# A change to a kernel

A Trainium2 kernel in Tile. Each change is traced through the code before it is run; then its result is given, and at the end why.

## The inputs

From the reference program:

~~~python
D_MODEL = 1024
BATCH = 1
SEQ = 512
DEPTH = 2
HEAD_DIM = 64
A_GROUPS = ((128, 1), (512, 4), (2048, 16))
A_HEADS_PER_GROUP = 4
A_HEADS = A_HEADS_PER_GROUP * len(A_GROUPS)
A_WIDTH = A_HEADS * HEAD_DIM
B_HEADS = D_MODEL // HEAD_DIM
B_WIDTH = B_HEADS * HEAD_DIM
N_A = DEPTH // 2
N_B = DEPTH - N_A
D_FF = 2816
CONV_W = 3
ROPE_DIM = HEAD_DIM // 4
ROPE_THETA = 500000.0
BLK = 128
EPS = 1e-6
NEG = -1e30
kernel_name = "yoco_dilated_fox_convffn_trunk"
_drawn_inputs = setup_inputs
def setup_inputs(seed: int = 0) -> dict:
    key = jax.random.key(seed)
    ks = jax.random.split(key, 14)
    def nrm(k, shape, fan_in):
        return jax.random.normal(k, shape, jnp.float32) * fan_in ** -0.5
    return {
        "x": jax.random.normal(ks[0], (BATCH, SEQ, D_MODEL), jnp.float32),
        "norm_gains": 1.0 + 0.05 * jax.random.normal(ks[1], (DEPTH, 4, D_MODEL), jnp.float32),
        "w_qkv_a": nrm(ks[2], (N_A, D_MODEL, 3 * A_WIDTH), D_MODEL),
        "w_o_a": nrm(ks[3], (N_A, A_WIDTH, D_MODEL), A_WIDTH),
        "w_q_b": nrm(ks[4], (N_B, D_MODEL, B_WIDTH), D_MODEL),
        "w_o_b": nrm(ks[5], (N_B, B_WIDTH, D_MODEL), B_WIDTH),
        "kv_norm": 1.0 + 0.05 * jax.random.normal(ks[6], (D_MODEL,), jnp.float32),
        "w_kvf": nrm(ks[7], (D_MODEL, 2 * B_WIDTH + B_HEADS), D_MODEL),
        "b_f": 3.0 + 0.5 * jax.random.normal(ks[8], (B_HEADS,), jnp.float32),
        "w_up": nrm(ks[9], (DEPTH, D_MODEL, 2 * D_FF), D_MODEL),
        "conv_w": nrm(ks[10], (DEPTH, CONV_W, 2 * D_FF), CONV_W),
        "conv_b": 0.01 * jax.random.normal(ks[11], (DEPTH, 2 * D_FF), jnp.float32),
        "w_down": nrm(ks[12], (DEPTH, D_FF, D_MODEL), D_FF),
    }
def setup_inputs(seed=0):
    import zlib
    import numpy as np
    out = dict(_drawn_inputs(seed))
    spreads = {}
    factors = {'conv_b': 4.734}
    for name, (base, spread) in spreads.items():
        noise = np.random.default_rng([zlib.crc32(name.encode()), seed]).standard_normal(out[name].shape)
        drawn = base * np.exp(spread * noise) if base else spread * noise
        out[name] = __import__('jax').numpy.asarray(drawn.astype(out[name].dtype))
    for name, factor in factors.items():
        out[name] = (out[name] * factor).astype(out[name].dtype)
    return out
~~~

## The kernel

This version passes the check below. Parts that the changes do not touch are left out, as marked.

~~~python
from contextlib import ExitStack
import concourse.bass as bass
import concourse.tile as tile
from concourse import mybir
from concourse.masks import make_identity
from concourse._compat import with_exitstack
F32 = mybir.dt.float32
F32R = mybir.dt.float32r
BF16 = mybir.dt.bfloat16
AF = mybir.ActivationFunctionType
ALU = mybir.AluOpType
D = 1024
T = 512
NB = 4
KD = D // 128
HD = 64
DFF = 2816
NF = DFF // 128
EPS = 1e-6
# ... lines 20 to 26 stand in the diff
        self.ahead, self.ahead_dma = 4, 2
        self.raw, self.ready, self.half_done = {}, {}, []
        self.n_dma = self.n_split = self.n_get = 0
    def load(self, n):
        while self.n_dma < min(n, len(self.pieces)):
            raw = self.new_raw(self.n_dma)
            for dst, src in self.pieces[self.n_dma](raw):
                self.nc.sync.dma_start(dst, src)
            self.raw[self.n_dma] = raw
            self.n_dma += 1
    def high(self):
        if self.n_split < len(self.pieces):
            self.load(self.n_split + 1 + self.ahead_dma)
            raw, pair = self.raw.pop(self.n_split), self.new_pair()
            self.nc.scalar.copy(pair[:, 0], raw)
            self.half_done.append((raw, pair))
    def low(self):
        if self.half_done:
            raw, pair = self.half_done.pop()
            self.nc.vector.tensor_tensor(pair[:, 1], raw, pair[:, 0].bitcast(F32), ALU.subtract)
            self.ready[self.n_split] = (pair[:, 0], pair[:, 1])
            self.n_split += 1
    def take(self, k):
        self.load(self.n_split + k + self.ahead_dma)
        raws = [self.raw.pop(self.n_split + i) for i in range(k)]
        self.n_split += k
        return raws
    def high_added(self):
        self.load(self.n_split + 1 + self.ahead_dma)
        raw, pair = self.raw.pop(self.n_split), self.new_pair()
        self.nc.scalar.copy(pair[:, 0], raw)
        self.nc.scalar.activation(pair[:, 1], raw, AF.Copy, scale=-1.0)
        self.nc.gpsimd.dma_start(pair[:, 1], raw, accum_op=ALU.add)
        self.ready[self.n_split] = (pair[:, 0], pair[:, 1])
        self.n_split += 1
    def split(self, n):
        while self.n_split < min(n, len(self.pieces)):
            self.high()
            self.low()
    def get(self):
        self.n_get += 1
        self.split(self.n_get + self.ahead - 1)
        return self.ready.pop(self.n_get - 1)
@with_exitstack
def trunk_kernel(ctx, tc, x, norm_gains, w_qkv_a, w_o_a, w_q_b, w_o_b, kv_norm, w_kvf, b_f,
                 w_up, conv_w, conv_b, w_down, rope, out):
    nc = tc.nc
    act, dve, pool, pe, sp = nc.scalar, nc.vector, nc.gpsimd, nc.tensor, nc.sync
    cst = ctx.enter_context(tc.tile_pool(name="cst", bufs=1))
    p8 = ctx.enter_context(tc.tile_pool(name="p8", bufs=16))
# ... lines 77 to 80 left out
    def t8(shape, dt=F32, name="t8"):
        return p8.tile(shape, dt, tag="t8", name=name)
    def t4(shape, dt=F32, name="t4"):
        return p4.tile(shape, dt, tag="t4", name=name)
    def t2(shape, dt=F32, name="t2"):
        return p2.tile(shape, dt, tag="t2", name=name)
# ... lines 87 to 109 left out
        add(lambda raw, s=s: [(raw.rearrange("p (k c) -> p k c", k=2), cols(wqkv, 2 * s, 2, 1792, 512))])
    def add_rows(w, chunks):
        for kc in chunks:
            add(lambda raw, kc=kc: [(raw, w[kc * 128:(kc + 1) * 128, :])])
    def add_cols(w, c):
        add(lambda raw, c=c: [(raw.rearrange("p (k c) -> p k c", k=8), cols(w, 0, 8, c, 128))])
    dT = [tc.dram_tile([ND, 128, 2048], F32, name=f"dT{l}") for l in range(2)]
    def add_ffn(l):
        for c in range(NF):
            add_cols(w_up[l], c * 128)
            add_cols(w_up[l], DFF + c * 128)
        for j in range(ND):
# ... lines 122 to 129 stand in the diff
        for s in range(4):
            add(lambda raw, hf=hf, s=s: [(raw.rearrange("p (k c) -> p k c", k=2),
                                          cols(w_kvf, 2 * s, 2, 1024 + hf * 512, 512))])
            if hf == 1 and s == 0:
                add_cols(w_q_b[0], 0)
        if hf == 0:
# ... lines 136 to 139 left out
    add_rows(w_o_b[0], range(8))
    add_ffn(1)
    early = []
    def new_raw(n):
        if n >= 6:
            return t4([128, 1024], name="wraw")
        if n % 2 == 0:
            early.append(t8([128, 2, 1024], name="wearly"))
        return early[-1][:, n % 2]
    W = Weights(nc, new_raw, lambda: t8([128, 2, 1024], F32R, name="w"), pieces)
    ctx.enter_context(tc.manual_schedule())
    h = cst.tile([128, NB, D], F32, name="h")
    def load_x(b):
        sp.dma_start(h[:, b, :], xv[b * 128:(b + 1) * 128, :])
    def load_gain(src, name):
        t = t4([128, D], name=name)
        sp.dma_start(t, bass.AP(tensor=src.tensor, offset=src.offset, ap=[[0, 128], [1, D]]))
# ... lines 157 to 186 left out
    for part in range(2):
# ... lines 188 to 197 left out
    same = cst.tile([128, 4], F32, name="same")
# ... lines 199 to 203 left out
    def mm3(o, ah, al, bh, bl, first, last, shared=False):
        pe.matmul(o, ah, bh, start=first, stop=False, skip_group_check=shared)
        pe.matmul(o, ah, bl, start=False, stop=False, skip_group_check=shared)
        pe.matmul(o, al, bh, start=False, stop=last, skip_group_check=shared)
    def rstd_h(b):
        ss = small(1, "s1")
        junk = t2([128, D], BF16, name="junk")
# ... lines 211 to 216 left out
    H2 = (slice(0, 512), slice(512, 1024))
    def normed(b, r, gain):
        xn = t4([128, D], name="xn")
        for s, g in zip(H2, gain):
            dve.scalar_tensor_tensor(xn[:, s], h[:, b, s], r, g, ALU.mult, ALU.mult)
        return xn
    def by_half(gain):
        return [gain[:, s] for s in H2]
# ... lines 225 to 234 stand in the diff
            act.activation(junk[:, :s.stop - s.start], o, AF.Square, scale=1.0 / 32, accum_out=ss[:, n % 2:n % 2 + 1])
            if last:
                act.activation(sd, ss[:, n % 2:n % 2 + 1], AF.Sqrt, bias=v)
            elif n == 0:
                dve.tensor_scalar(v, ss[:, 0:1], EPS, None, ALU.add)
            else:
                dve.tensor_tensor(v, v, ss[:, n % 2:n % 2 + 1], ALU.add)
            dve.tensor_tensor(m[:, s], o, self.gain[:, s], ALU.mult)
        def add(self, b, parts=(slice(0, D),), done=None):
            _, m, sd, _ = self.st.pop(b)
            r = small(1, "rs")
            dve.reciprocal(r, sd)
            for s in parts:
                dve.scalar_tensor_tensor(h[:, b, s], m[:, s], r, h[:, b, s], ALU.mult, ALU.add)
                if done is not None:
                    done(s)
    def new_xT(name):
        hi = [t8([128, 4, T], F32R, name=f"{name}h{i}") for i in range(2)]
        lo = [t8([128, 4, T], F32R, name=f"{name}l{i}") for i in range(2)]
        return hi, lo
    def transpose_in(b, xn, xT):
        for i in range(2):
# ... lines 257 to 259 left out
            s = slice(b * 128, b * 128 + 128)
            hi, lo = xT[0][i], xT[1][i]
            act.copy(hi[:, :, s], pt)
            dve.tensor_tensor(lo[:, :, s], pt, hi[:, :, s].bitcast(F32), ALU.subtract)
    def xs(xT, kc, s):
        return xT[0][kc // 4][:, kc % 4, s], xT[1][kc // 4][:, kc % 4, s]
    def feat_mm(w, xT, o, s):
        wh, wl = (t.rearrange("p (k c) -> p k c", k=8) for t in w)
        for kc in range(KD):
            bh, bl = xs(xT, kc, s)
# ... lines 270 to 300 stand in the diff
            else:
                self.weight(n - 1)
                for b in range(NB):
                    if b == 2:
                        hook()
                    for kc in range(n):
# ... lines 307 to 337 stand in the diff
            self.r[b] = rstd_h(b)
            self.xn[b] = normed(b, self.r[b], by_half(self.gain_next))
        def transpose(self, b):
            if self.xT is None:
# ... lines 342 to 347 stand in the diff
        def norm(self, b):
            self.r[b] = rstd_h(b)
            self.xn[b] = xn = t4([128, D], name="xn")
            dve.tensor_scalar(xn, h[:, b, :], self.r[b], None, ALU.mult)
        def transpose(self, b):
            if self.xT is None:
                self.xT = new_xT(self.name)
                self.nT = [t8([128, 4, T], name=f"nT{i}") for i in range(2)]
            xn, s = self.xn.pop(b), slice(b * 128, b * 128 + 128)
            pts, xfs = [], []
            for i in range(2):
                pt = bank([128, 4, 128], name="xt_ps")
                for k in range(4):
                    pe.transpose(pt[:, k, :], xn[:, (4 * i + k) * 128:(4 * i + k + 1) * 128], ident)
                xf = t2([128, 4, 128], name="xf")
                dve.tensor_tensor(xf, pt, self.gains[:, 4 * i:4 * i + 4, None].to_broadcast([128, 4, 128]), ALU.mult)
                pts.append(pt)
                xfs.append(xf)
            for i, xf in enumerate(xfs):
                hi, lo = self.xT[0][i][:, :, s], self.xT[1][i][:, :, s]
                act.copy(hi, xf)
                dve.tensor_tensor(lo, xf, hi.bitcast(F32), ALU.subtract)
            for i, pt in enumerate(pts):
                act.copy(self.nT[i][:, :, s], pt)
        def second(self, xT, kc):
            n, g = self.nT[kc // 4][:, kc % 4, :], self.gains[:, 8 + kc:9 + kc]
            hi, lo = xs(xT, kc, ALL)
# ... lines 375 to 389 stand in the diff
                self.out(b)
    def first_products(bd, n):
        bd.norm(3)
        outs = [bank([128, T], name="first") for _ in range(n)]
        ws = []
        for i, o in enumerate(outs):
            ws.append(W.get())
            feat_mm(ws[i], bd.xT, o, LO)
            if i == 0:
                bd.transpose(2)
            if i == 2:
                bd.transpose(3)
        for w, o in zip(ws, outs):
            feat_mm(w, bd.xT, o, HI)
        return outs
    def load_conv(l):
        rows = t2([44, 4, 128], name="cv_rows")
        for j in range(3):
            sp.dma_start(rows[:, j, :], conv_w[l, j].rearrange("(c p) -> c p", p=128))
        sp.dma_start(rows[:, 3, :], conv_b[l].rearrange("(c p) -> c p", p=128))
# ... lines 410 to 417 left out
    def down_sums(pairs, place, queue, behind):
        live, n = [], len(pairs)
        for i in range(n + 1 + behind):
            if i < n:
                l, j = pairs[i]
                a, b = place()
                live.append((a, b))
                r = w_down[l][j * 256:j * 256 + 256, :].rearrange("(c p) d -> c p d", p=128)
                sp.dma_start(a, r[0])
                sp.dma_start(b[:, 0:512], r[1, :, 512:1024])
                sp.dma_start(b[:, 512:1024], r[1, :, 0:512])
            if 1 <= i <= n:
                a, b = live[i - 1]
                dve.tensor_tensor(a[:, 0:512], a[:, 512:1024], a[:, 0:512], ALU.subtract)
                dve.tensor_tensor(a[:, 512:1024], b[:, 0:512], a[:, 512:1024], ALU.subtract)
                dve.tensor_tensor(b[:, 0:512], b[:, 0:512], a[:, 0:512], ALU.subtract)
                dve.tensor_tensor(b[:, 512:1024], b[:, 512:1024], b[:, 0:512], ALU.subtract)
            i -= 1 + behind
            if i >= 0:
                l, j = pairs[i]
                for q, t in enumerate(live[i]):
                    queue.dma_start(dT[l][j, :, q * 1024:q * 1024 + 1024], t)
            yield
    def in_one():
        t = t8([128, 2, 1024], name="dsums")
        return t[:, 0], t[:, 1]
    def in_two():
# ... lines 445 to 466 stand in the diff
                ps = banks[s]
                act.activation(bb[:, s, :], ps, AF.Identity, bias=cp[:, 3, ch:ch + 1], scale=cp[:, 2, ch:ch + 1])
                dve.scalar_tensor_tensor(bb[:, s, 1:], ps[:, :T - 1], cp[:, 1, ch:ch + 1], bb[:, s, 1:],
                                         ALU.mult, ALU.add)
                dve.scalar_tensor_tensor(bb[:, s, 2:], ps[:, :T - 2], cp[:, 0, ch:ch + 1], bb[:, s, 2:],
                                         ALU.mult, ALU.add)
                if s == 0 and between is not None:
                    between()
            return bb
        gated = []
        def product():
            if gated:
                c, bb = gated.pop()
                if c - 1 in hc:
                    pool.dma_start(hD[c - 1], hc.pop(c - 1))
                hc[c] = t2([128, T], name="hc")
                dve.tensor_tensor(hc[c], bb[:, 0, :], bb[:, 1, :], ALU.mult)
        def glu(c, bb):
            act.activation(bb[:, 0, :], bb[:, 0, :], AF.Gelu_apprx_tanh)
            gated.append((c, bb))
        def post(c, banks, between=None):
            product()
            glu(c, taps(c, banks, between))
        xT = None
        XA, XB = [], []
        def sums_in():
            v = [t8([128, 4, T], name=f"xsum{i}") for i in range(2)]
# ... lines 494 to 509 left out
        def split_pair(pair, src, n=1024):
# ... lines 511 to 513 left out
        def seven_weights(c):
# ... lines 515 to 517 left out
            a11, a12, a21, a22 = r0[:, 0:512], r0[:, 512:1024], r1[:, 0:512], r1[:, 512:1024]
            act.copy(w[0][:, 0], r0)
            dve.tensor_tensor(sa[:, 0:512], a11, a21, ALU.subtract)
            dve.tensor_tensor(sb[:, 0:512], a21, a22, ALU.add)
            yield
            dve.tensor_tensor(sa[:, 512:1024], sb[:, 0:512], a11, ALU.subtract)
            act.copy(w[1][:, 0], sa)
            dve.tensor_tensor(sb[:, 512:1024], a12, sa[:, 512:1024], ALU.subtract)
            yield
            dve.tensor_tensor(w[1][:, 1], sa, w[1][:, 0].bitcast(F32), ALU.subtract)
            act.copy(w[2][:, 0], sb)
            yield
            dve.tensor_tensor(w[0][:, 1], r0, w[0][:, 0].bitcast(F32), ALU.subtract)
            act.copy(w[3][:, 0, 0:512], a22)
            yield
            dve.tensor_tensor(w[2][:, 1], sb, w[2][:, 0].bitcast(F32), ALU.subtract)
            yield
            dve.tensor_tensor(w[3][:, 1, 0:512], a22, w[3][:, 0, 0:512].bitcast(F32), ALU.subtract)
# ... lines 536 to 538 left out
        def plain_weights(c):
            for _ in range(2):
                if c < NF - 2:
                    W.high()
                    W.low()
                else:
                    W.high_added()
# ... lines 546 to 599 stand in the diff
                    db[key] = bank([128, 512], name="acc")
                product_of(db[key], ac, q, w, c, bp, j == 0)
        def combine_one(bp):
            a, b, c, d = db[bp, 0], db[bp, 1], db[bp + 2, 0], db[bp + 2, 1]
            p1, u, u3 = (t2([128, 512], name="dsum") for _ in range(3))
            act.copy(p1, a)
            dve.tensor_tensor(u, b, p1, ALU.add)
            dve.tensor_tensor(c, c, u, ALU.add)
# ... lines 608 to 623 stand in the diff
                    mul_one(j, bp)
            for j in range(1, ND - 2):
                if j > 1:
                    mul_one(j, 0)
                    mul_one(j, 1)
                if j + 3 < ND:
# ... lines 630 to 666 stand in the diff
        def up(w, o, kcs):
            wh, wl = (t.rearrange("p (k c) -> p k c", k=8) for t in w)
            for kc in kcs:
                bh, bl = xs(xT, kc, ALL)
                mm3(o, wh[:, kc, :], wl[:, kc, :], bh, bl, kc == 0, kc == KD - 1)
        base = W.n_get
        first = first_products(bd, 4)
        xT = bd.xT
        post(0, first[0:2])
        post(1, first[2:4])
        W.ahead = 1
        W.split(base + 8)
        extra = sums_in()
        begun = None
        before = None
        for c in range(2, NF):
            if c == NF - 4:
                pair_load(0)
            steps = weights(c + 2) if c + 2 < NF else iter(())
            banks = [bank([128, T], name="up") for _ in range(2)]
            if c in SEVEN:
                w = halves.pop(c)
                W.n_get += 2
                x11, x21, x22 = [(xT[0][i], xT[1][i], s) for i, s in ((0, LO), (1, LO), (1, HI))]
                o1, o2, o3, o4 = banks[0][:, LO], banks[0][:, HI], banks[1][:, LO], banks[1][:, HI]
                s1, s12, s17 = (t2([128, 256], name="csum") for _ in range(3))
# ... lines 693 to 698 left out
                bb = taps(*before)
# ... lines 700 to 713 left out
                next(steps, None)
                dve.tensor_tensor(o3, o3, s12, ALU.add)
                next(steps, None)
                dve.tensor_tensor(o2, o2, s1, ALU.add)
            else:
                for s in range(2):
                    if s == 0 and begun:
                        w, banks[0] = begun
                        up(*begun, range(4, KD))
                        begun = None
                    else:
                        up(W.get(), banks[s], range(KD))
                    if s == 0 and before:
                        post(*before, (lambda: pair_lows(0)) if c == NF - 1 else None)
                        if c >= NF - 2:
                            pair_highs(c - NF + 2)
                            pair_sums(c - NF + 3)
                    next(steps, None)
                    next(extra, None)
            run(steps)
            before = c, banks
            if c == NF - 3:
                pair_sums(0)
        post(*before, lambda: pair_lows(1))
        pair_highs(2)
        pair_sums(3)
# ... lines 740 to 749 stand in the diff
    xP = new_xT("xp")
    xn = {}
    def by_fourth(a, spec="p k (l r) -> p k r l"):
        return a.rearrange(spec, r=4)
    def reorder(*blocks):
        for i in range(2):
            for b in blocks:
                for part in range(2):
                    src = by_fourth(xT[part][i][:, :, b * 128:b * 128 + 128])
                    dst = xP[part][i].rearrange("p k (r l) -> p k r l", r=4)[:, :, :, b * 32:b * 32 + 32]
                    pool.tensor_copy(dst, src.bitcast(F32))
    def ax(g, b, kc):
        return xs(xP if g else xT, kc, slice(b * 128, b * 128 + 128))
    qks, qkT, PT, V = {}, {}, {}, {}
    def qk_post(g, b, o):
        if b == 0:
            qks[g] = t8([128, 4, 8, HD], name=f"qk{g}")
        qk = qks[g][:, b]
        act.copy(qk.rearrange("p a d -> p (a d)"), o)
        tu = t2([128, 2, 8, 16], name="tu")
# ... lines 770 to 786 left out
    def softmax(g, b, hd, s, mask, p):
        keep = st[:, g, b] if g else st0[:, b]
# ... lines 789 to 877 left out
    def combine(g, pr):
        t = ow.pop((g, pr))
        if pr == 0:
            OT[g] = t8([128, 2, 2, T], F32R, name=f"OT{g}")
        act.copy(OT[g][:, 0, pr, :], t)
        dve.tensor_tensor(OT[g][:, 1, pr, :], t, OT[g][:, 0, pr, :].bitcast(F32), ALU.subtract)
    def v_proj0(between):
        banks = []
        ws = [[t.rearrange("p (k c) -> p k c", k=4) for t in W.get()] for _ in range(2)]
        for b in range(4):
            if b % 2 == 0:
                banks.append(bank([128, 2, 256], name="v_ps"))
            for kc in range(KD):
                wh, wl = ws[kc // 4]
                ah, al = ax(0, b, kc)
                mm3(banks[b // 2][:, b % 2, :], ah, al, wh[:, kc % 4, :], wl[:, kc % 4, :],
                    kc == 0, kc == KD - 1)
            if b == 1:
                V[0] = t4([128, 4, 256], name="V0")
            if b % 2:
# ... lines 898 to 903 stand in the diff
    W.ahead = 1
    ws, qk_banks = {}, {}
    def norm0(b):
        xn[b] = normed(b, rstd_h(b), gain0)
    def transpose0(b):
        transpose_in(b, xn.pop(b), xT)
    def qk0(b, *pieces):
        if b not in qk_banks:
            qk_banks[b] = bank([128, T], name="qk_ps")
        for s in pieces:
            if s not in ws:
                ws[s] = [t.rearrange("p (k c) -> p k c", k=2) for t in W.get()]
            wh, wl = ws[s]
            for k in range(2):
                kc = 2 * s + k
                ah, al = ax(0, b, kc)
                mm3(qk_banks[b], ah, al, wh[:, k, :], wl[:, k, :], kc == 0, kc == KD - 1)
    norm0(0)
    W.split(1)
    transpose0(0)
    W.split(2)
# ... lines 925 to 927 left out
    W.split(3)
# ... lines 929 to 944 left out
    W.split(5)
    qk_post(0, 2, qk_banks[2])
    qk0(3, 0, 1, 2, 3)
    W.ahead = 4
    W.split(6)
    qk_post(0, 3, qk_banks[3])
    reorder(2, 3)
    def wide_proj(g, name, post, between):
        banks = [bank([128, T], name=name) for _ in range(4)]
        for s in range(4):
            w = W.get()
            wh, wl = (t.rearrange("p (k c) -> p k c", k=2) for t in w)
            for b in range(4):
                for k in range(2):
                    kc = 2 * s + k
                    ah, al = ax(g, b, kc)
                    mm3(banks[b], ah, al, wh[:, k, :], wl[:, k, :], kc == 0, kc == KD - 1)
                if s == 3:
# ... lines 963 to 976 stand in the diff
        [L(p_transpose, 0, 0)],
        [L(scores, 0, 2), L(scores, 0, 3), L(p_transpose, 0, 1)],
        [L(p_transpose, 0, 2)],
# ... lines 980 to 1018 left out
    bd = Boundary(load_gain(norm_gains[0, 1], "gain01"), load_gain(norm_gains[0, 2], "gain02"), "xb")
    Proj(6, 4, lambda kc: (OT[kc // 2][:, 0, kc % 2, :], OT[kc // 2][:, 1, kc % 2, :])).finish(bd, 4, late)
    bd2 = SharedBoundary(load_gain(norm_gains[0, 3], "gain03"), gcol, "xk")
# ... lines 1022 to 1027 left out
    dve.tensor_tensor(wfl, wf, wfh.bitcast(F32), ALU.subtract)
    bfc = sml.tile([16, 1], F32, tag="bfc", name="bfc", bufs=1)
    sp.dma_start(bfc, b_f.rearrange("(p o) -> p o", o=1))
    kst = {}
    def halves(hh):
        own = slice(64 * hh, 64 * hh + 64)
        return own, slice(64 - 64 * hh, 128 - 64 * hh)
    def keys(c):
        o = bank([128, T], name="k_ps")
        feat_mm(W.get(), bd2.xT, o, ALL)
        if c % 2 == 0:
            kst[c // 2] = t8([128, 4, T], F32R, name=f"kst{c // 2}")
        ts = [kst[(2 * c + hh) // 4][:, (2 * c + hh) % 4, :] for hh in range(2)]
        for hh in range(2):
            own, _ = halves(hh)
            act.copy(ts[hh][own], o[own])
        for hh in range(2):
            own, other = halves(hh)
            dve.tensor_tensor(ts[hh][other], o[own], ts[hh][own].bitcast(F32), ALU.subtract)
    Vt = {}
    def values(banks, w, s, blocks):
        for b in blocks:
            for k in range(2):
                kc = 2 * s + k
                ah, al = xs(bd2.xT, kc, slice(b * 128, b * 128 + 128))
                mm3(banks[b], ah, al, w[0][:, k, :], w[1][:, k, :], kc == 0, kc == KD - 1)
# ... lines 1054 to 1082 stand in the diff
        t = t4([128, 2, T], name="ck")
        s = cd[2 * j:2 * j + 2, :]
        sp.dma_start(t, bass.AP(tensor=s.tensor, offset=s.offset, ap=[[0, 128], [T, 2], [1, T]]))
        cks[j] = t
    qT = {}
    qps = {}
    def q_part(j, i):
        if j >= 8:
            return
        if i == 0:
            qps[j] = (bank([128, T], name="q_ps"), [t.rearrange("p (k c) -> p k c", k=8) for t in W.get()])
        o, (wh, wl) = qps[j]
        for kc in (2 * i, 2 * i + 1):
            bh, bl = xs(xTq, kc, ALL)
            mm3(o, wh[:, kc, :], wl[:, kc, :], bh, bl, kc == 0, kc == KD - 1)
    def q_high(j):
# ... lines 1099 to 1101 left out
        qT[j] = t = t8([128, 2, 2, T], F32R, name="qst")
        for hh in range(2):
            own, _ = halves(hh)
            act.copy(t[own, 0, hh], o[own])
    def q_low(j):
        if j >= 8:
            return
        o, t = qps.pop(j)[0], qT[j]
# ... lines 1110 to 1115 left out
    def gates():
        fo = bank([16, T], name="f_ps")
        for kc in range(KD):
            bh, bl = xs(bd2.xT, kc, ALL)
            mm3(fo, wfh[:, kc, :], wfl[:, kc, :], bh, bl, kc == 0, kc == KD - 1)
        z = t2([16, T], name="z")
        act.activation(z, fo, AF.Identity, bias=bfc)
        yield
        u = t2([16, T], name="u")
        e = t2([16, T], name="e")
# ... lines 1126 to 1130 left out
        dve.scalar_tensor_tensor(e, u, -1.0, e, ALU.add, ALU.subtract)
        dve.tensor_scalar(z, z, 0.0, None, ALU.min)
        lg = t2([16, T], name="lg")
# ... lines 1134 to 1137 left out
        dve.tensor_tensor(lg, lg, e, ALU.subtract)
        dve.tensor_tensor(z, z, lg, ALU.subtract)
        dve.memset(u, 1.0)
        yield
        dve.tensor_tensor_scan(c8, u, z, 0.0, ALU.mult, ALU.add)
        dve.tensor_scalar(c8, c8, 8.0, None, ALU.mult)
        yield
# ... lines 1145 to 1152 stand in the diff
            if kc % 4 == 0:
                for part, name in zip(xTq, ("xqh", "xql")):
                    part.append(t8([128, 4, T], F32R, name=f"{name}{kc // 4}"))
            bd2.second(xTq, kc)
        if 1 <= c <= 5:
            next(gate)
        if c in (0, 1):
            next(down1)
        if c == 6:
            sp.dma_start(cd, c8)
    cqp = bank([128, 4, 16], name="cq_ps")
    for b in range(4):
        pe.transpose(cqp[:, b, :], c8[:, b * 128:(b + 1) * 128], ident[:16, :16])
    cq = sml.tile([128, 4, 16], F32, tag="cq", name="cq", bufs=1)
    dve.tensor_copy(cq, cqp)
# ... lines 1168 to 1174 stand in the diff
            q_part(0, 1)
            load_ck(0)
        elif s == 1:
            q_part(0, 2)
# ... lines 1179 to 1182 left out
    for b in range(4):
        keep_values(1, b, banks[b])
    prob = {}
    bia = {}
    def f_bias(j, i):
        n = (i + 1) * 128
        bias = t4([128, 2, T], name="bias")
# ... lines 1190 to 1228 left out
    def f_transpose(j, i):
        p, _ = prob.pop((j, i))
# ... lines 1231 to 1263 left out
    po = Proj(8, 4, lambda kc: (OTb[kc // 2][:, 0, kc % 2, :], OTb[kc // 2][:, 1, kc % 2, :]))
    wo = W.n_get + 7
    fill = [(kc, b) for b in range(2) for kc in range(4)]
    W.ahead, W.ahead_dma = 1, 1
# ... lines 1268 to 1273 left out
    for n in range(N + 3):
        live = n < N
# ... lines 1276 to 1295 left out
        if n >= N + 3 - len(fill):
            po.both(*fill[n - N - 3 + len(fill)])
# ... lines 1298 to 1304 left out
        if live and (i == 1 if j < 6 else (j, i) >= (6, 1) and W.n_split < wo + 4):
            W.high()
    f_out_low(7)
# ... lines 1308 to 1314 stand in the diff
_OUTS = [((1, 512, 1024), "float32")]
def _rope_table():
    import numpy as np
# ... lines 1318 to 1324 left out
def kernel(**inputs):
# ... lines 1326 to 1336 left out
    for i, (shape, dtype) in enumerate(_OUTS):
# ... lines 1338 to 1343 left out
~~~

## The check

Each version is built for the chip and then run in the instruction-level simulator with its race detector on. The run must end, and the outputs must be finite and agree with the reference within bounds. A version can fail by a data race, a semaphore race, a deadlock, NaN or inf, wrong values, a read of memory that it has not written, or a refusal by the build. The simulator fills memory that was never written with NaN and refuses most reads of bytes that still belong to an earlier tile. Tile gives a tile its slot at its first write; tiles of one tag take their slots in the order in which the code first writes them, while other ready work may be reordered; a deadlock over slots is found when the kernel is built.

## Change 1, to the kernel above

~~~diff
--- before.py
+++ after.py
@@ -20,7 +20,8 @@
 NEG = -1e30
 BIG = 3.0e38
 SEVEN = range(6, 19, 2)
-ND = 8
+ND = NF // 2
+LAST = 4
 class Weights:
     def __init__(self, nc, new_raw, new_pair, pieces):
         self.nc, self.new_raw, self.new_pair, self.pieces = nc, new_raw, new_pair, pieces
@@ -122,8 +123,7 @@
             add(lambda raw, j=j: [(raw[:, 0:512], w_down[l][j * 256:j * 256 + 128, 0:512]),
                                   (raw[:, 512:1024], dT[l][j, :, 0:512])])
             add(lambda raw, j=j: [(raw, dT[l][j, :, 512:1536])])
-        plain = [*range(2 * ND, NF)]
-        add_rows(w_down[l], [*plain[:2], *range(1, 2 * ND, 2), *plain[2:]])
+        add_rows(w_down[l], range(1, NF, 2))
     add_rows(w_o_a[0], range(6))
     add_ffn(0)
     for hf in range(2):
@@ -225,10 +225,10 @@
     class Mix:
         def __init__(self, gain):
             self.gain, self.st = gain, {}
-        def half(self, b, hf, o):
-            if hf == 0:
+        def half(self, b, n, hf, o):
+            if n == 0:
                 self.st[b] = (small(2, "ss"), t4([128, D], name="mix"), small(1, "sd"), small(1, "vr"))
-            self.part(b, hf, o, H2[hf], hf == 1)
+            self.part(b, n, o, H2[hf], n == 1)
         def part(self, b, n, o, s, last):
             ss, m, sd, v = self.st[b]
             junk = t2([128, 512], BF16, name="junk")
@@ -270,31 +270,29 @@
             mm3(o[:, s], wh[:, kc, :], wl[:, kc, :], bh, bl, kc == 0, kc == KD - 1)
     ALL, LO, HI = slice(0, 512), slice(0, 256), slice(256, 512)
     class Proj:
-        def __init__(self, KC, R, get_act, begin=0, banks=None):
-            self.KC, self.R, self.get_act, self.begin = KC, R, get_act, begin
-            self.w, self.banks, self.done = {}, {} if banks is None else banks, set()
+        def __init__(self, KC, R, get_act):
+            self.KC, self.R, self.get_act = KC, R, get_act
+            self.w, self.banks, self.done = {}, {}, set()
         def weight(self, kc):
-            while self.begin + len(self.w) <= kc:
-                self.w[self.begin + len(self.w)] = W.get()
+            while len(self.w) <= kc:
+                self.w[len(self.w)] = W.get()
             return self.w[kc]
-        def step(self, kc, b, hf, part=slice(0, 512)):
+        def step(self, kc, b, hf):
             ah, al = self.get_act(kc)
             w = self.weight(kc)
             s = slice(b * 128, b * 128 + 128)
-            c = slice(hf * 512 + part.start, hf * 512 + part.stop)
             if kc == 0:
                 self.banks[b, hf] = bank([128, 512], name="acc")
-            mm3(self.banks[b, hf][:, part], ah[:, s], al[:, s], w[0][:, c], w[1][:, c],
-                kc == 0, kc == self.KC - 1, part.start > 0 or self.begin > 0)
+            mm3(self.banks[b, hf], ah[:, s], al[:, s], w[0][:, H2[hf]], w[1][:, H2[hf]], kc == 0, kc == self.KC - 1)
         def both(self, kc, b):
             if (kc, b) not in self.done:
                 self.done.add((kc, b))
                 for hf in range(2):
                     self.step(kc, b, hf)
-        def finish(self, bd, ahead, hook=None):
+        def finish(self, bd, ahead, hook=None, meanwhile=iter(())):
             n = self.KC - self.R
             if hook is None:
-                for kc in range(self.begin, n):
+                for kc in range(n):
                     for b in range(NB):
                         self.both(kc, b)
                     self.w[kc] = None
@@ -307,31 +305,28 @@
                         self.both(kc, b)
             for b in range(NB):
                 for hf in range(2):
-                    if bd.narrow == (b, hf):
-                        for q, part in enumerate((slice(0, 256), slice(256, 512))):
-                            for i in range(self.R):
-                                self.step(n + i, b, hf, part)
-                            bd.part(b, 1 + q, self.banks[b, hf][:, part], part)
-                        continue
                     for i in range(self.R):
                         if b == 0 and hf == 0:
                             W.ahead = ahead + self.R - i
                         self.step(n + i, b, hf)
-                    bd.half(b, hf, self.banks[b, hf])
+                    bd.half(b, hf, hf, self.banks[b, hf])
+                    next(meanwhile, None)
             W.ahead = 4
     class Boundary:
-        narrow = None
+        order = (0, 1, 2, 3)
+        narrow = False
         def __init__(self, gain_mix, gain_next, name):
             self.mix, self.gain_next, self.name = Mix(gain_mix), gain_next, name
             self.xn, self.r = {}, {}
             self.xT = None
-        def half(self, b, hf, o):
-            self.mix.half(b, hf, o)
-            if hf == 0:
-                if b >= 2:
-                    self.transpose(b - 2)
-                if b >= 1:
-                    self.norm(b - 1)
+        def half(self, i, n, hf, o):
+            b = self.order[i]
+            self.mix.half(b, n, hf, o)
+            if n == 0:
+                if i >= 2:
+                    self.transpose(self.order[i - 2])
+                if i >= 1:
+                    self.norm(self.order[i - 1])
             else:
                 self.mix.add(b)
         def norm(self, b):
@@ -342,6 +337,7 @@
                 self.xT = new_xT(self.name)
             transpose_in(b, self.xn.pop(b), self.xT)
     class SharedBoundary(Boundary):
+        order = (2, 3, 0, 1)
         def __init__(self, gain_mix, gains, name):
             super().__init__(gain_mix, None, name)
             self.gains = gains
@@ -375,15 +371,16 @@
             act.activation(hi, n, AF.Identity, scale=g)
             dve.scalar_tensor_tensor(lo, n, g, hi.bitcast(F32), ALU.mult, ALU.subtract)
     class Final:
-        narrow = (NB - 1, 1)
+        order = (2, 3, 0, 1)
+        narrow = True
         def __init__(self, gain_mix):
             self.mix = Mix(gain_mix)
         def out(self, b):
             self.mix.add(b, H2, lambda s: sp.dma_start(outv[b * 128:(b + 1) * 128, s], h[:, b, s]))
-        def half(self, b, hf, o):
-            self.mix.half(b, hf, o)
-            if hf:
-                self.out(b)
+        def half(self, i, n, hf, o):
+            self.mix.half(self.order[i], n, hf, o)
+            if n:
+                self.out(self.order[i])
         def part(self, b, n, o, s):
             self.mix.part(b, n, o, slice(512 + s.start, 512 + s.stop), n == 2)
             if n == 2:
@@ -445,22 +442,8 @@
         return [t4([128, 1024], name="dsums") for _ in range(2)]
     def ffn(l, bd, cp, nxt, ahead):
         hD = tc.dram_tile([NF, 128, T], F32, name="hD")
-        hraw, hs, hc = {}, {}, {}
-        def load_h(j):
-            if j < NF // 2:
-                hraw[j] = t4([128, 2, T], name="hraw")
-                sp.dma_start(hraw[j], hD[2 * j:2 * j + 2].rearrange("c p t -> p c t"))
-        def prep(j):
-            if j < NF // 2:
-                load_h(j + 1)
-                hs[j] = t = t8([128, 2, 2, T], F32R, name="hs")
-                src = hraw.pop(j)
-                act.copy(t[:, 0], src)
-                dve.tensor_tensor(t[:, 1], src, t[:, 0].bitcast(F32), ALU.subtract)
-        def get_act(kc):
-            if kc % 2 == 0 and kc // 2 + 1 not in hs:
-                prep(kc // 2 + 1)
-            return hs[kc // 2][:, 0, kc % 2], hs[kc // 2][:, 1, kc % 2]
+        sD = tc.dram_tile([ND, 128, 256], F32, name="sD")
+        hc = {}
         def taps(c, banks, between=None):
             bb = t4([128, 2, T], name="bb")
             for s, ch in ((0, c), (1, NF + c)):
@@ -546,54 +529,58 @@
                 yield
         def weights(c):
             return seven_weights(c) if c in SEVEN else plain_weights(c)
-        keep, one, two = {}, {}, {}
+        acts, one, two, raws, later2 = {}, {}, {}, {}, {}
         H = slice(0, 512), slice(512, 1024)
-        a11, s1_, s3_, s2_, a12, a22 = (slice(i * 256, i * 256 + 256) for i in range(6))
-        sums, t4r = {}, {}
+        a11, s1_, s3_, s2_ = (slice(i * 256, i * 256 + 256) for i in range(4))
         def pair_load(j):
             if j < ND:
-                keep[j] = k = t8([128, 1536], name="dkeep")
+                acts[j] = k = t8([128, 1024], name="dact")
                 sp.dma_start(k[:, 0:512], hD[2 * j])
-                sp.dma_start(k[:, 1024:1536], hD[2 * j + 1])
+                sp.dma_start(k[:, s2_], hD[2 * j + 1, :, 256:512])
         def pair_sums(j):
             pair_load(j + 1)
-            k = keep[j]
+            k = acts[j]
             dve.tensor_tensor(k[:, s3_], k[:, a11], k[:, s1_], ALU.subtract)
-            dve.tensor_tensor(k[:, s1_], k[:, s1_], k[:, a22], ALU.add)
+            dve.tensor_tensor(k[:, s1_], k[:, s1_], k[:, s2_], ALU.add)
             dve.tensor_tensor(k[:, s2_], k[:, s1_], k[:, a11], ALU.subtract)
+            pool.dma_start(sD[j], k[:, s2_])
         def pair_highs(j):
-            src = [*W.take(2), keep[j][:, 0:1024]]
+            raws[j] = [*W.take(2), acts.pop(j)]
             one[j] = [t8([128, 2, 1024], F32R, name="w") for _ in range(3)]
-            for w, r in zip(one[j], src):
+            for w, r in zip(one[j], raws[j]):
                 act.copy(w[:, 0], r)
-            sums[j] = src
         def pair_lows(j):
-            for w, r in zip(one[j], sums.pop(j)):
+            for w, r in zip(one[j], raws.pop(j)):
                 dve.tensor_tensor(w[:, 1], r, w[:, 0].bitcast(F32), ALU.subtract)
-        def load_t4(j):
+        def load_two(j):
             if j < ND:
-                t4r[j] = t2([128, 512], name="dt4")
-                sp.dma_start(t4r[j], dT[l][j, :, 1536:2048])
+                later2[j] = k, r4 = t4([128, 768], name="dact2"), t2([128, 512], name="dt4")
+                sp.dma_start(k[:, 0:256], sD[j])
+                sp.dma_start(k[:, 256:768], hD[2 * j + 1])
+                sp.dma_start(r4, dT[l][j, :, 1536:2048])
         def pair_two(j):
+            if j >= ND:
+                return
             r1, = W.take(1)
-            load_t4(j + 1)
-            k, r4 = keep.pop(j), t4r.pop(j)
-            w, ac = (t8([128, 2, 1024], F32R, name="w") for _ in range(2))
-            t4p = t4([128, 2, 512], F32R, name="wsum")
+            load_two(j + 1)
+            k, r4 = later2.pop(j)
+            w, ac = t8([128, 2, 1024], F32R, name="w"), t8([128, 2048], F32R, name="w")
+            t4l = t2([128, 512], F32R, name="dt4l")
             act.copy(w[:, 0], r1)
-            dve.tensor_tensor(k[:, s2_], k[:, a12], k[:, s2_], ALU.subtract)
-            act.copy(t4p[:, 0], r4)
-            act.copy(ac[:, 0, 0:768], k[:, 768:1536])
+            dve.tensor_tensor(k[:, 0:256], k[:, 256:512], k[:, 0:256], ALU.subtract)
+            act.copy(ac[:, 1536:2048], r4)
+            act.copy(ac[:, 0:768], k)
             dve.tensor_tensor(w[:, 1], r1, w[:, 0].bitcast(F32), ALU.subtract)
-            dve.tensor_tensor(t4p[:, 1], r4, t4p[:, 0].bitcast(F32), ALU.subtract)
-            dve.tensor_tensor(ac[:, 1, 0:768], k[:, 768:1536], ac[:, 0, 0:768].bitcast(F32), ALU.subtract)
-            two[j] = ac, w, t4p
+            dve.tensor_tensor(t4l, r4, ac[:, 1536:2048].bitcast(F32), ALU.subtract)
+            dve.tensor_tensor(ac[:, 768:1536], k, ac[:, 0:768].bitcast(F32), ALU.subtract)
+            av = ac[:, 0:1536].rearrange("p (s c) -> p s c", s=2)
+            two[j] = (av[:, 0], av[:, 1]), (w[:, 0], w[:, 1]), (ac[:, 1536:2048], t4l)
         db = {}
-        def product_of(o, ac, q, w, c, bp, first):
+        def product_of(o, a, q, w, c, bp, first=False):
             s = slice(q * 256 + bp * 128, q * 256 + bp * 128 + 128)
-            mm3(o, ac[:, 0, s], ac[:, 1, s], w[:, 0, c], w[:, 1, c], first, False, True)
+            mm3(o, a[0][:, s], a[1][:, s], w[0][:, c], w[1][:, c], first, False, True)
         def mul_one(j, bp):
-            wa, wb, ac = one[j]
+            wa, wb, ac = [(t[:, 0], t[:, 1]) for t in one[j]]
             for key, q, w, c in (((bp, 0), 0, wa, H[0]), ((bp, 1), 3, wb, H[1]),
                                  ((bp + 2, 0), 2, wb, H[0]), ((bp + 2, 1), 1, wa, H[1])):
                 if j == 0:
@@ -608,16 +595,19 @@
             act.copy(u3, c)
             dve.tensor_tensor(b, d, u, ALU.add)
             dve.tensor_tensor(d, d, u3, ALU.add)
+        def p_11(j, bp):
+            product_of(db[bp, 0], two[j][0], 1, two[j][1], H[0], bp)
+        def p_21(j, bp):
+            product_of(db[bp + 2, 0], two[j][0], 2, two[j][2], H[0], bp)
+        def p_12(j, bp, part=slice(0, 512)):
+            product_of(db[bp, 1][:, part], two[j][0], 0, two[j][1], slice(512 + part.start, 512 + part.stop), bp)
         def mul_two(j, bp):
-            ac, w, t4p = two[j]
-            product_of(db[bp, 0], ac, 1, w, H[0], bp, False)
-            product_of(db[bp + 2, 0], ac, 2, t4p, H[0], bp, False)
-            product_of(db[bp, 1], ac, 0, w, H[1], bp, False)
+            for p in (p_11, p_21, p_12):
+                p(j, bp)
         def run(steps):
             for _ in steps:
                 pass
-        def down_pairs(po):
-            n = 2 * ND
+        def down(nxt, ahead):
             pair_highs(3)
             for bp in range(2):
                 for j in range(2):
@@ -630,37 +620,49 @@
                     pair_sums(j + 3)
                     pair_lows(j + 2)
                     pair_highs(j + 3)
-                    if j + 3 == ND - 1:
-                        load_h(ND)
                 elif j + 3 == ND:
                     pair_lows(j + 2)
-                if j == ND - 3:
-                    W.high_added()
-            W.high_added()
-            prep(ND)
-            load_t4(0)
+                    load_two(0)
+            pair_two(0)
             for bp in range(2):
                 for j in (ND - 2, ND - 1):
                     mul_one(j, bp)
                 combine_one(bp)
+                pair_two(bp + 1)
             one.clear()
-            W.n_get += n
-            pair_two(0)
             for bp in range(2):
-                for kc in (n, n + 1):
-                    for b in (bp, bp + 2):
-                        po.both(kc, b)
-            pair_two(1)
-            for j in range(ND):
-                if j < ND - 2:
-                    pair_two(j + 2)
-                if j == ND - 1:
-                    W.n_get += ND
-                if j >= ND - 2:
-                    W.split(W.n_split + 2)
-                for bp in range(2):
+                for j in range(2):
                     mul_two(j, bp)
-                del two[j]
+            pair_two(3)
+            for j in range(2, ND - LAST):
+                mul_two(j, 0)
+                mul_two(j, 1)
+                two.pop(j)
+                pair_two(j + 2)
+            for j in range(ND - LAST + 2, ND):
+                pair_two(j)
+            W.n_get += 3 * ND
+            last = range(ND - LAST, ND)
+            for i, b in enumerate(nxt.order):
+                if ahead and i < 3:
+                    W.split(W.n_split + 1)
+                if b >= 2:
+                    nxt.half(i, 0, 1, db[b, 1])
+                    for j in last:
+                        p_21(j, b - 2)
+                    nxt.half(i, 1, 0, db[b, 0])
+                    continue
+                for j in last:
+                    p_11(j, b)
+                nxt.half(i, 0, 0, db[b, 0])
+                parts = (slice(0, 256), slice(256, 512)) if nxt.narrow and i == NB - 1 else (slice(0, 512),)
+                for q, part in enumerate(parts):
+                    for j in last:
+                        p_12(j, b, part)
+                    if len(parts) > 1:
+                        nxt.part(b, 1 + q, db[b, 1][:, part], part)
+                    else:
+                        nxt.half(i, 1, 1, db[b, 1])
         def half_mm(o, w, x, s, start):
             for k in range(4):
                 mm3(o, w[:, 0, k, :], w[:, 1, k, :], x[0][:, k, s], x[1][:, k, s], start and k == 0, k == 3, True)
@@ -740,10 +742,8 @@
         pair_lows(2)
         product()
         pool.dma_start(hD[NF - 1], hc.pop(NF - 1))
-        po = Proj(NF, 4, get_act, 2 * ND, db)
-        down_pairs(po)
+        down(nxt, ahead)
         W.ahead = 4
-        po.finish(nxt, ahead)
     st0 = sml.tile([128, 4, 8], F32, tag="st0", name="st0", bufs=1)
     st = sml.tile([128, 3, 4, 8], F32, tag="st", name="st", bufs=1)
     xT = new_xT("xa")
@@ -898,6 +898,7 @@
                 act.copy(V[0][:, b - 1:b + 1, :], banks[b // 2])
                 for f in between[b // 2]:
                     f()
+                next(down0)
     def later(f, *a):
         return lambda: f(*a)
     L = later
@@ -963,14 +964,14 @@
                     post(g, b, banks[b])
             for f in between[s]:
                 f()
-            next(down0, None)
+            next(down0)
     def v_post(g, b, o):
         if b == 0:
             for i in (1, 2):
                 V[i] = t4([128, 4, 256], name=f"V{i}")
         act.copy(V[1][:, b, :], o[:, 0:256])
         dve.tensor_copy(V[2][:, b, :], o[:, 256:512])
-    down0 = down_sums([(0, j) for j in range(ND)] + [(1, j) for j in range(10 - ND)], in_one, sp, 1)
+    down0 = down_sums([(0, j) for j in range(ND)] + [(1, 0)], in_one, sp, 1)
     v_proj0([[L(qk_transpose, 0, 0), L(qk_transpose, 0, 1)],
              [L(qk_transpose, 0, 2), L(qk_transpose, 0, 3), L(scores, 0, 0), L(scores, 0, 1)]])
     wide_proj(1, "qk_ps", qk_post, [
@@ -1054,29 +1055,33 @@
     def value_weight():
         return [t.rearrange("p (k c) -> p k c", k=2) for t in W.get()]
     def keep_values(hf, b, o):
-        if b == 0:
+        if hf not in Vt:
             Vt[hf] = t8([128, 4, 512], name=f"Vt{hf}")
         (act.copy if b % 2 else dve.tensor_copy)(Vt[hf][:, b, :], o)
-    bd2.norm(3)
+    down1 = down_sums([(1, j) for j in range(1, 8)], in_two, pool, 0)
+    first, second = bd2.order[:2], bd2.order[2:]
+    bd2.norm(second[1])
     banks = [bank([128, 512], name="v_ps") for _ in range(4)]
     wv = []
     W.ahead = 1
-    for sp_, blocks in ((0, (0, 1)), (2, (0, 1)), (0, (2,)), (2, (2,)), (0, (3,)), (2, (3,))):
+    for sp_, blocks in ((0, first), (2, first), (0, second[:1]), (2, second[:1]), (0, second[1:]), (2, second[1:])):
         if len(wv) < 4:
             wv += [value_weight(), value_weight()]
         for b in blocks:
             for s in (sp_, sp_ + 1):
                 values(banks, wv[s], s, (b,))
-            if (sp_, b) == (2, 0):
-                bd2.transpose(2)
-        if (sp_, blocks) == (0, (2,)):
-            bd2.transpose(3)
+            if (sp_, b) == (2, first[0]):
+                bd2.transpose(second[0])
+        if (sp_, blocks) == (0, second[:1]):
+            bd2.transpose(second[1])
             W.ahead = 3
-        if blocks[0] > 1:
+        if len(blocks) == 1:
             W.split(min(W.n_split + 1, W.n_get + W.ahead))
-        if sp_ == 2 and blocks[-1] > 1:
-            for bb in (blocks[0] - 2, blocks[0]):
+        if sp_ == 2 and len(blocks) == 1:
+            for bb in (first[second.index(blocks[0])], blocks[0]):
                 keep_values(0, bb, banks[bb])
+        if blocks == second[1:]:
+            next(down1)
     del wv
     cks = {}
     def load_ck(j):
@@ -1145,8 +1150,6 @@
     cd = tc.dram_tile([16, T], F32, name="cd")
     xTq = [], []
     gate = gates()
-    down1 = down_sums([(1, j) for j in range(10 - ND, ND)], in_two, pool, 0)
-    next(down1)
     for c in range(8):
         keys(c)
         for kc in range(2 * c, min(2 * c + 2, KD)):
@@ -1168,7 +1171,7 @@
     banks = [bank([128, 512], name="v_ps") for _ in range(4)]
     for s in range(4):
         values(banks, value_weight(), s, range(4))
-        next(down1, None)
+        next(down1)
         if s == 0:
             W.ahead = 2
             q_part(0, 0)
@@ -1308,7 +1311,7 @@
     W.ahead, W.ahead_dma = 4, 2
     cp = conv_columns(load_conv(1))
     bd = Boundary(load_gain(norm_gains[1, 1], "gain11"), load_gain(norm_gains[1, 2], "gain12"), "xc")
-    po.finish(bd, 4)
+    po.finish(bd, 4, meanwhile=down_sums([(1, j) for j in range(8, ND)], in_two, pool, 0))
     ffn(1, bd, cp, Final(load_gain(norm_gains[1, 3], "gain13")), 0)
 _INS = ["x", "norm_gains", "w_qkv_a", "w_o_a", "w_q_b", "w_o_b", "kv_norm", "w_kvf", "b_f",
         "w_up", "conv_w", "conv_b", "w_down"]
~~~

### Trace

1. The hunks, in order.
   - `ND` goes 8 → 11 and `LAST = 4` is new. `dT` now has 11 entries.
   - The plain rows become `range(1, NF, 2)`, 11 pieces.
   - `Mix.half` gains `n`. `Proj` loses `begin`, `banks` and `part`. `finish` gains `meanwhile`.
   - `Boundary.half` takes an index into `order`. `SharedBoundary` and `Final` use (2, 3, 0, 1).
   - `ffn` drops `hraw`/`hs` and gains DRAM `sD`.
   - `pair_load`, `pair_sums`, `pair_highs` and `pair_two` use tags t8, t4 and t2 anew. `down` replaces `down_pairs`.
   - `down0`, `down1` and the new `meanwhile` generator change lengths. The value loop follows `bd2.order`.

2. Does the weight stream line up? `add_ffn` adds 44 column pieces, then 2·11 = 22, then 11 rows, so 33 for the down product. `pair_highs` takes 2 for each of j = 0..10 (22). `pair_two` takes 1 for each of j = 0..10 (11). The order is all highs first, since `pair_highs(10)` runs at loop j = 7 and `pair_two(0)` follows the loop. `W.n_get += 3 * ND` adds 33. The stream agrees.

3. Do the bare `next(down0)` calls run out? There are 11 + 1 = 12 pairs with `behind` 1, so 14 yields. `v_proj0` makes 2 calls and each `wide_proj` makes 4. Three such projections give 14. Not every `wide_proj` call is printed, but the old count of 12 yields matches three.

4. `down1`: 7 pairs with `behind` 0 give 8 yields. The calls are 2 where `blocks == second[1:]`, 2 at c in (0, 1) and 4 in the value loop, 8 in all. `meanwhile` has 3 pairs, 4 yields and 8 calls with a default. The layer 1 pairs are 0, then 1..7, then 8..10, so each `dT[1]` entry is written before `ffn(1)` reads it.

5. Pair algebra. `acts[j]` holds a11 at 0:256, s1_ (a12) at 256:512, then s3_ and s2_. `s2_` is loaded with `hD[2j+1, :, 256:512]`, which is a22. s3 = a11 − a12, s1 = a12 + a22, s2 = s1 − a11. Old a21 sat at 1024:1280 and a22 at 1280:1536, the same values. `pair_two` reloads `sD[j]` into 0:256 and `hD[2j+1]` into 256:768, and it needs a12 − s2. The old code had `k[:, a12] - k[:, s2_]`, where `a12` was columns 1024:1280, the first half of `hD[2j+1]`. The new `k[:, 256:512]` is that same half, so the result is unchanged. `product_of` indexes quarters 0 (the difference), 1 and 2, as the old `ac` did.

6. Is the last `hD` written before it is read? `pool.dma_start(hD[NF - 1], ...)` stands before `down`. `pair_load(10)` runs in `pair_sums(9)` inside it. This closes on program order with tracked DRAM tiles.

7. t8 slots in the first half of `down`, with `bufs=16`. After `pair_highs(3)`: `one[0..3]` takes 12, plus `acts[3]` and `acts[4]`, 14. At j = 1 `acts[5]` makes 15, and `pair_highs(4)` takes the slots of `one[0]`, whose last read `mul_one(0, 1)` is already written. This fits.

8. t8 slots in the second half. `pair_two(j)` writes `w` and `ac`, two t8 tiles. The loop j = 2..6 builds `two[4..8]`, then `range(9, 11)` builds `two[9]` and `two[10]`. On entry to the last loop `two[7..10]` are all live: 8 slots.

9. The last loop in layer 0, `nxt` = `bd2`, order (2, 3, 0, 1). The value of `ahead` is in an omitted call. Layer 1 passes 0, and layer 0 needs a nonzero value for the test `if ahead` to have a use.
   - i = 0, b = 2: `W.split(W.n_split + 1)` writes pair 1 of the `w_kvf` weights (9 slots). `half(0, 0, 1, ...)` follows, then `p_21`.
   - i = 1, b = 3: pair 2 (10). `norm(2)` writes a t4 tile.
   - i = 2, b = 0: pair 3 (11). Then `p_11(j, 0)`, then `half(2, 0, 0, ...)`, where `n == 0` and `i >= 2` call `transpose(2)`.
   No `W.get()` stands in this loop, so the three pairs stay live until `value_weight()` later.

10. What does `transpose(2)` write? `new_xT` gives 4 t8 tiles of [128, 4, 512] float32 (8 KiB), and `nT` gives 2 more. All six get their first write in this call: hi and lo for i = 0, 1, then `act.copy(self.nT[i][:, :, s], pt)`. 11 + 6 = 17, against 16 slots.

11. Can one of the eight be free by then? Still to come are `p_12(j, 0)` for j = 7..10, then `p_11(j, 1)` and `p_12(j, 1)`. `p_11` and `p_12` read `w` (`two[j][1]`) and `ac` (`two[j][0]`). So each of the eight is last read by `p_12(j, 1)` at i = 3. None is free. The six new tiles are read by `second` and the projections after `ffn`.

12. Could execution get past this? `nT[1]` waits for `p_12(7, 1)`. On the TensorE queue `transpose(3)` stands before it, called from `half(3, 0, 0, ...)`, and reads `xn[3]`. That comes from `norm(3)`, called at i = 2 right after `transpose(2)`, through `rstd_h` (partly omitted). If its square or root is on ScalarE, it sits behind the blocked `act.copy` into `nT[1]`; the Trainium skill's PSUM page says ScalarE queues are strict FIFO and matmuls keep program order. The cycle then closes on the engines too. `tc.manual_schedule()` is in force, so the slot is asked for at the written place, with its release only later in that order.

13. Was the old count lower? In the old `finish` with R = 4: `hs[9]`, `hs[10]` (2), four weights, six tiles, 12 plus `ahead`, which leaves room up to `ahead` = 4. So the passing version fits, and the new 8 in place of 6 with three extra pairs overruns by one.

14. Remaining places. PSUM: `db` holds 8 banks. By i = 2 the four of b = 2, 3 have been read, so two for each transpose are available. Layer 1: `Final` has no transpose and `ahead` is 0, so its t8 count stays at 8. `Final.part(b, 1 + q, ...)` follows `half(3, 0, 0, ...)` with b = 1, which created `st[1]`. `pair_two(bp + 1)` gives `two[1]` and `two[2]`, and `pair_two(3)` follows. In the value loop, blocks 2 and 3 are transposed before the loop and 0 and 1 inside it, as `order` requires.

15. Weighing: arithmetic, piece order and generator counts agree. The one fault found is a demand for 17 t8 slots out of 16 in layer 0's last loop, provided the unseen `ahead` is nonzero. Its release lies behind the request, so a slot deadlock at build is the forecast.

Verdict before the run: it deadlocks (chance of passing: 17 in 100).

### Result

The version deadlocked.

~~~text
DeadlockException: Deadlock detected!
Tile nT1_4966 (needed by I-4986, InstTensorCopy from kernel.py::367) is waiting for a slot of tag 't8' of pool 'p8' (bufs=16); all of that tag's slots are held by nT0_4965, w_4789, w_4790, w_4824, w_4825, w_4841, w_4842, w_4853, w_4854, w_4865, w_4897, w_4938, xkh0_4961, xkh1_4962, xkl0_4963, xkl1_4964.
If the tiles on a line above must be live at the same time, raise bufs= for their tag or give some of them another tag.
  line 1343, in kernel: with _tile.TileContext(nc) as tc:
~~~

## Trying a fix

Steps 9 to 11 found this fault: tile `nT1_4966` is the seventeenth request on `t8`, `bufs=16`. The third early weight pair, `w_4938`, sets it off. The repair must spare one slot; leaving that pair to `value_weight()`, which splits what is missing, does so.

~~~diff
--- before.py
+++ after.py
@@ -645,5 +645,5 @@
             last = range(ND - LAST, ND)
             for i, b in enumerate(nxt.order):
-                if ahead and i < 3:
+                if ahead and i < 2:
                     W.split(W.n_split + 1)
                 if b >= 2:
~~~

At `transpose(2)` the tag now holds eight tiles of `two[7..10]`, two split pairs and six boundary tiles: exactly 16. The remaining two iterations ask for no other t8 tile. The third pair is written in the value loop, after `p_12(j, 1)` ends the eight. No spare slot remains at the peak, and the deadlock may have hidden a shortage of t4 slots, whose count is not printed, around `down1`, `meanwhile` or layer 1. The t8 count itself looks firm. Chance of passing: 77 in 100.

The patched version passed the check.

The run confirms that one slot was missing and that no hidden t4 or layer 1 fault stops the check; the patched version was not run on a chip. It cures the fault and gives up one early split; all else in the change stays. `nT1_4966` is the seventeenth tile that must be live at once, not the seventeenth request on the tag.

## Why change 1 failed

The rule that decides the case is that a tile takes its slot at its first write, and under `tc.manual_schedule()` a release written later in the code cannot serve it if that release depends, by data or by the written order of an engine, on work that waits for that write. After the change, eight tiles of `two[7..10]`, three early pairs and the six boundary tiles make 17, and the eight are released only after `p_12(j, 1)`, which is written after `transpose(2)`. Before the change, the last phase kept two `hs` tiles and four weights beside the boundary's six tiles, 12 in all, which left four of `bufs=16` for early weights.

On a chip. The build stops while the instructions are being ordered, so no program exists and nothing reaches a chip.

The trace in hindsight. Steps 8 to 11 decided it, and the build message and the patched version bear out their count.

Step 5 is false in its labels: "s1_ (a12) at 256:512", "s3 = a11 − a12, s1 = a12 + a22" and "Old a21 sat at 1024:1280". In the code before the change `a12` is the slice 1024:1280, the first half of `hD[2j+1]`; 256:512 is `s1_`, the second half of `hD[2j]`, so both sums use that half and not a12. The algebra it checks is unaffected.

Step 9 inferred a nonzero `ahead` from a call left out; the early pairs among the holders bear it out. Step 3 rested on unprinted `wide_proj` calls, and step 12 on a partly omitted `rstd_h`.

To carry over. When a change keeps tiles live to the end of a phase and also prefetches or allocates the next phase's tiles in the same tag, add up the slots at each first write in code order. Under a manual schedule, check that every release needed is written before that first write or, if written later, stands on another engine and neither depends on nor is queued behind work that waits for it; otherwise, check that no such release depends on work that waits for it.
